# Transformer block: modulated norm, state-space mixing with attention, gated MLP

A Trainium2 kernel in Tile, and a series of changes to it. Each change is traced through the code, then its result is given.

The kernel runs one transformer block over 256 tokens of width 2048, held as two tiles of 128 rows. SP streams weight tiles into the `raw` ring, ScalarE and VectorE split each one that `ahead` loads into a float32r high and low part, and TensorE sums three products of these parts in PSUM. `u_copy` regroups the first projection into `U`, with token 4j+i on partition block i and column j, and `ssm_batch` handles each of eight 128-channel groups `m` and stores its activated output, split high and low, in `yT`. `step` interleaves these generators with the projections and attention heads; then `z` gates `yT` into `mixS`, the output projection adds to `x1`, and the gated MLP follows. Pools give each tag a fixed number of slots, and waits and slot reuse follow from the tracked accesses of each tile.

## The inputs

The reference program's inputs, by name, type and shape:

~~~text
x: float32 [1, 256, 2048]
c: float32 [1, 2048]
w_ada: float32 [1, 2048, 12288]
b_ada: float32 [1, 12288]
norm1_w: float32 [1, 2048]
w_in: float32 [1, 2048, 4096]
ssm_a_re: float32 [1, 64, 64]
ssm_a_im: float32 [1, 64, 64]
ssm_log_dt: float32 [1, 64]
ssm_b_re: float32 [1, 64, 64, 16]
ssm_b_im: float32 [1, 64, 64, 16]
ssm_c_re: float32 [1, 64, 16, 64]
ssm_c_im: float32 [1, 64, 16, 64]
ssm_d: float32 [1, 64, 16]
ssm_w_glu: float32 [1, 1024, 1024]
q_norm_w: float32 [1, 128]
k_norm_w: float32 [1, 128]
w_out: float32 [1, 2048, 2048]
norm2_w: float32 [1, 2048]
w_ffn_gate: float32 [1, 2048, 5632]
w_ffn_up: float32 [1, 2048, 5632]
w_ffn_down: float32 [1, 5632, 2048]
~~~

## The kernel

This version passes the check below. Parts that the changes do not touch are left out, as marked.

~~~python
import math
from contextlib import ExitStack
import concourse.bass as bass
import concourse.tile as tile
from concourse import mybir
F32 = mybir.dt.float32
F32R = mybir.dt.float32r
I32 = mybir.dt.int32
AF = mybir.ActivationFunctionType
ALU = mybir.AluOpType
AX = mybir.AxisListType
PSUM = bass.MemoryType.PSUM
D = 2048
HID = 5632
NB_F = HID // 512
EPS = 1e-6
LA = 1
LM = 2
NHL = 3
RAW = 6
HP = 60
NTAB = 6
NT = 3
TB = 1.2
SB = 2.2
UC = (1, 0, 1)
TPC = (0, 1)
BO = (0, 2, 4, 6, 1, 3, 5, 7)
TI = 2
TH = 1
HP2 = 1
U0 = 9
LORD = (3, 0, 1, 2)
HH = 100
NPT = 2
NEX = 1.6
NEX2 = 0.9
NDB = 7
DV = ((4, 12, 4),)
DV0 = 80
DVS = 6
GPE = ()
QN_ACT = True
NS1 = 30
NBC = 10
RATE = 1.45
LEAD = 2
COLS = {}
_w = 0
for _n, _k in (("c", 16), ("w1", 16), ("w2", 16), ("bsh1", 16), ("bsc1", 16), ("bsh2", 16), ("bsc2", 16),
               ("wq", 1), ("wk", 1), ("are", 32), ("aim", 32), ("ldt", 32), ("d", 32), ("id", 128)):
    COLS[_n] = (_w, _w + _k)
    _w += _k
NSM = _w
def body(tc, sm, tabs, bc, brow, x, wada, wg2, win, wglu, wout, wgate, wup, wdown, out):
    nc = tc.nc
    V, A, PE, G, SP = nc.vector, nc.scalar, nc.tensor, nc.gpsimd, nc.sync
    es = ExitStack()
    pool = lambda name, bufs=1, **k: es.enter_context(tc.tile_pool(name=name, bufs=bufs, **k))
    const = pool("const")
    ring = pool("ring")
    act = pool("act")
    xp = pool("xp")
    acc_p = pool("accp", space=PSUM)
    ms_p = pool("msp", space=PSUM)
    def acc(shape, name="acc"):
        return acc_p.tile(shape, F32, name=name, tag="acc", bufs=2)
    def ms(shape, name="ms"):
        return ms_p.tile(shape, F32, name=name, tag="ms", bufs=3)
    smt = const.tile([128, NSM], F32, name="smt")
    A.dma_start(smt, sm)
    xt = [xp.tile([128, D], F32, name=f"x{t}", tag="x", bufs=2) for t in range(2)]
    for t in range(2):
        A.dma_start(xt[t], x[t])
    col = lambda n: smt[:, COLS[n][0]:COLS[n][1]]
    ident = col("id")
    ones = const.tile([128, 128], F32, name="ones")
    V.memset(ones, 1.0)
    def rsqrt(pool_, v, n, tag):
        y = pool_.tile([128, n], F32, name="rsy" + tag)
        t = pool_.tile([128, n], F32, name="rst" + tag)
        V.tensor_scalar(out=y.bitcast(I32), in0=v.bitcast(I32), scalar1=1, scalar2=None, op0=ALU.arith_shift_right)
        V.tensor_scalar(out=y.bitcast(I32), in0=y.bitcast(I32), scalar1=-1, scalar2=0x5F3759DF, op0=ALU.mult, op1=ALU.add)
        for _ in range(3):
            V.tensor_tensor(out=t, in0=y, in1=y, op=ALU.mult)
            V.tensor_tensor(out=t, in0=t, in1=v, op=ALU.mult)
            V.tensor_scalar(out=t, in0=t, scalar1=-0.5, scalar2=1.5, op0=ALU.mult, op1=ALU.add)
            V.tensor_tensor(out=y, in0=y, in1=t, op=ALU.mult)
        return y
    es.enter_context(tc.manual_schedule(engines={mybir.EngineType.SP}))
    def load(src):
        raw = ring.tile([128, 2, 512], F32, name="raw", bufs=RAW)
        SP.dma_start(raw.rearrange("p k n -> p (k n)"), src)
        return raw
# ... lines 95 to 104 left out
    def ahead(n, place=None):
        while len(ready) < n and order:
            raw = load(order.pop())
            if place:
                hl = place([128, 2, 2, 512], "whl", F32R)
                hi, lo = hl[:, 0], hl[:, 1]
            else:
                hi = ring.tile([128, 2, 512], F32R, name="whi", bufs=NHL)
                lo = ring.tile([128, 2, 512], F32R, name="wlo", bufs=NHL)
            with tc.high_priority(offset=HP):
                A.copy(hi, raw)
            with tc.high_priority(offset=HP2):
                V.tensor_tensor(out=lo, in0=raw, in1=hi.bitcast(F32), op=ALU.subtract)
            ready.append((hi, lo))
    def take():
        ahead(LA)
        return ready.pop(0)
    def split(dst, src):
        A.copy(dst[:, :, 0], src)
        V.tensor_tensor(out=dst[:, :, 1], in0=src, in1=dst[:, :, 0].bitcast(F32), op=ALU.subtract)
    def mm_tok(ps, lhs, hl, j, first, last, ts_=range(2)):
        hi, lo = hl
        for t in ts_:
            for n, (a, w) in enumerate(((0, hi), (0, lo), (1, hi))):
                PE.matmul(ps[t] if type(ps) is list else ps[:, t], lhsT=lhs(a, t), rhs=w[:, j], start=first and n == 0, stop=last and n == 2)
    s1 = ExitStack()
    sp1 = lambda name, bufs=1, **k: s1.enter_context(tc.tile_pool(name=name, bufs=bufs, **k))
    p1 = sp1("p1")
    p2 = sp1("p2")
    P8 = lambda shape, name, dt=F32: p2.tile(shape, dt, name=name, tag="s8", bufs=7)
    T4 = lambda shape, name: p2.tile(shape, F32, name=name, tag="t4", bufs=2)
    T2 = lambda shape, name: p2.tile(shape, F32, name=name, tag="t2", bufs=2)
    def WK(name):
        w = p2.tile([128, 3, 512], F32, name=name, tag="wk", bufs=2)
        def part(i, *shape):
            n = math.prod(shape)
            names = "abcd"[:len(shape)]
            v = w[:, i, 0:n]
            return v.rearrange(f"p ({' '.join(names)}) -> p {' '.join(names)}", **dict(zip(names, shape)))
        return part
    cs = const.tile([128, 16], F32, name="cs")
    c7 = p1.tile([128, 16, 7], F32, name="c7")
    V.memset(c7, 0.0)
    with tc.high_priority(offset=HH):
        A.activation(cs, col("c"), AF.Tanh, scale=0.5)
        V.tensor_scalar(out=cs, in0=cs, scalar1=0.5, scalar2=0.5, op0=ALU.mult, op1=ALU.add)
        V.tensor_tensor(out=cs, in0=cs, in1=col("c"), op=ALU.mult)
        V.tensor_copy(c7[:, :, 3], cs)
    ada_ps = ms_p.tile([128, 512], F32, name="ada", bufs=1)
    V.memset(ada_ps, 0.0)
    sel = p1.tile([128, 4], F32, name="sel")
    V.reduce_sum(sel, ident.rearrange("p (q r) -> p r q", q=4)[:, 0:4], axis=AX.X)
    gcol = {n: const.tile([128, 16], F32, name=n) for n in ("g1", "sh1", "g2", "sh2")}
    gate1 = {}
    done_b = set()
    MOD = {0: ("sh1", "bsh1", None), 1: ("g1", "bsc1", "w1"), 3: ("sh2", "bsh2", None), 4: ("g2", "bsc2", "w2")}
    h_hook = []
    def EXTRA(si, n):
        if n == 0 and si < 7:
            return act, "act", 4
        if n == 1:
            return (act, "act", 4) if si < 3 else (xp, "x", 2)
    def ada_finish(parts, ev, whole=False):
        kind, g0, ng = parts[0]
        n = len(parts)
        pc = ms([128, ng, n], "adac")
        for j in range(ng):
            PE.matmul(pc[:, j], lhsT=ev[:, j * 128:(j + 1) * 128], rhs=ones[:, 0:1] if whole else sel[:, 0:n], start=True, stop=True)
        for i, (kind, g0, _) in enumerate(parts):
            cols = slice(g0, g0 + ng)
# ... lines 175 to 181 left out
    def ada_stream(sets):
        pend = None
        for si, parts in enumerate(sets):
# ... lines 185 to 194 left out
            for n, (i, h) in enumerate(steps):
# ... lines 196 to 198 left out
                for t in range(nb):
# ... lines 200 to 204 left out
                    if t == 2:
                        pr_ = home[0].tile([128, 2, 1024], F32, name="rawp", tag=home[1], bufs=home[2])
                    SP.dma_start(pr_[:, t - 2], src)
                    wts.append(pr_[:, t - 2])
                for t in reversed(range(nb)):
                    for j in range(nk):
                        kc = (h + t) * nk + j
                        q = kc % 4
                        PE.matmul(ps[32 * q:32 * q + 4, 0:w], lhsT=c7[:, kc, 3 - i:7 - i], rhs=wts[t][:, j * w:(j + 1) * w],
                                  start=q not in seen, stop=n == len(steps) - 1 and (nk == 2 or t == 0))
                        seen.add(q)
# ... lines 216 to 223 left out
            with tc.high_priority(offset=HH):
                A.copy(ev[:, 0:w], ps[:, 0:w])
            pend = (parts, ev)
            yield
# ... lines 228 to 238 left out
        for b in range(4):
            gb = g[:, b * 512:(b + 1) * 512]
            ps = ada_ps
            for h in range(8):
                wt = load(wada[8 + b, h])
                for j in range(2):
                    if b in GPE:
                        kc = 2 * h + j
                        q = kc % 4
                        PE.matmul(ps[32 * q:32 * q + 4], lhsT=c7[:, kc, 3:7], rhs=wt[:, j], start=kc < 4, stop=kc >= 12)
                        continue
                    V.scalar_tensor_tensor(out=gb, in0=wt[:, j], scalar=cs[:, 2 * h + j:2 * h + j + 1], in1=gb, op0=ALU.mult, op1=ALU.add)
# ... lines 251 to 254 left out
            pb = ms([128, 512], "adab")
            PE.matmul(pb, lhsT=ones, rhs=gb, start=True, stop=True)
            A.copy(gb, pb)
    def ada_dve():
        for kind, g0, ng in DV:
            gv = p1.tile([128, 512], F32, name="gv", tag="gv", bufs=1)
# ... lines 261 to 269 left out
            yield
            ada_finish([(kind, g0, ng)], gv, True)
    ada = ada_stream([[(0, 2 * p, 2), (1, 2 * p, 2)] for p in range(8)]
                     + [[v for v in [(k, 4 * b, 4) for b in range(4)] if v not in DV] for k in (3, 4)])
    adv = ada_dve()
    adn = [0]
    def ada_next():
        adn[0] += 1
        if adn[0] >= DV0 and adn[0] % DVS == 0:
            c = next(adv, -1.0)
            if c != -1.0:
                return c or 0.0
        return next(ada, None) or 0.0
    xnT = []
    rsx = p2.tile([128, 256], F32, name="rsx", tag="hd", bufs=1)
    def x_norm():
        ss1 = p1.tile([128, 2], F32, name="ss1")
        for h in range(2):
            xn = P8([128, 8, 256], f"xT{h}")
            for t in range(2):
                for i in range(2):
                    for k in range(4):
                        kc = h * 8 + i * 4 + k
                        PE.transpose(uacc[i][:, k, t * 128:(t + 1) * 128], xt[t][:, kc * 128:(kc + 1) * 128], ident)
                if h == 0:
                    junk = P8([128, D], "junk")
                    A.activation(junk, xt[t], AF.Square, accum_out=ss1[:, t:t + 1])
                    yield
            for i in range(2):
                (V.tensor_copy if i else A.copy)(xn[:, 4 * i:4 * i + 4], uacc[i])
            xnT.append(xn)
            yield
            if h == 0:
                with tc.high_priority(offset=HH):
# ... lines 304 to 306 left out
                    for t in range(2):
                        dg = T2([128, 128], "dgx")
                        V.tensor_scalar(out=dg, in0=ident, scalar1=rs1[:, t:t + 1], scalar2=None, op0=ALU.mult)
                        PE.matmul(rb[:, t * 128:t * 128 + 128], lhsT=ones, rhs=dg, start=True, stop=True)
                    A.copy(rsx, rb)
                yield
    def SC(n, w=32):
        return p1.tile([128, w], F32, name="ss_" + n)
    def tt(o, a, b, op):
        V.tensor_tensor(out=o, in0=a, in1=b, op=op)
    def ts(o, a, s1_, s2_, o0, o1=None):
        if o1 is None:
            V.tensor_scalar(out=o, in0=a, scalar1=s1_, scalar2=None, op0=o0)
        else:
            V.tensor_scalar(out=o, in0=a, scalar1=s1_, scalar2=s2_, op0=o0, op1=o1)
    dt_ = SC("dt"); ard = SC("ard"); th = SC("th"); tmpa = SC("ta"); tmpb = SC("tb"); tmpc = SC("tc"); tmpd = SC("td")
    pw = p1.tile([128, 5, 3, 32], F32, name="pw")
    rho4 = SC("rho4")
    el = p1.tile([128, 6, 2, 32], F32, name="el")
    bct = P8([128, 4, 32, 16], "bct")
    def s5_consts():
        MAGIC = 12582912.0
        stt = lambda o, a_, sc, b_, o0, o1: V.scalar_tensor_tensor(out=o, in0=a_, scalar=sc, in1=b_, op0=o0, op1=o1)
        def horner(o, x, cs_):
            ts(o, x, cs_[-1], None, ALU.mult)
            for c_ in cs_[-2:0:-1]:
                stt(o, o, c_, x, ALU.add, ALU.mult)
            ts(o, o, cs_[0], None, ALU.add)
        fact = math.factorial
        ki = p1.tile([128, 32], I32, name="ki")
        def vexp(o, x, kf, r):
            ts(r, x, -87.3, 88.7, ALU.max, ALU.min)
            ts(kf, r, 1.0 / math.log(2.0), MAGIC, ALU.mult, ALU.add)
            ts(kf, kf, MAGIC, None, ALU.subtract)
            for cst in (0.693359375, math.log(2.0) - 0.693359375):
                stt(r, kf, -cst, r, ALU.mult, ALU.add)
            ts(ki, kf, 127.0, 8388608.0, ALU.add, ALU.mult)
            horner(o, r, [1.0 / fact(n) for n in range(9)])
            tt(o, o, ki.bitcast(F32), ALU.mult)
            stt(o, x, -87.3, o, ALU.is_ge, ALU.mult)
# ... lines 347 to 377 left out
        def csq(ore, oim, re, im):
            tt(tmpd, re, im, ALU.mult)
            tt(dt_, im, im, ALU.mult)
            tt(ard, re, re, ALU.mult)
            tt(ore, ard, dt_, ALU.subtract)
            ts(oim, tmpd, 2.0, None, ALU.mult)
# ... lines 384 to 426 left out
    HV = ((slice(0, 64), slice(0, 16)), (slice(64, 128), slice(16, 32)))
    wv_t, te_p, rot_done = {}, {}, set()
    def te_parts(m):
        te = te_p[m // 2]
        T = te[:, 512 * (m % 2):512 * (m % 2) + 512].rearrange("p (q r c) -> p q r c", q=4, r=4)
        E = te[:, 1024:2048].rearrange("p (e q j) -> p e q j", e=2, q=8)
        return T, E[:, :, 4 * (m % 2):4 * (m % 2) + 4]
    def ssm_rot(mp):
        if mp == 2:
            te = xp.tile([128, D], F32, name="te", tag="x", bufs=2)
        else:
            te = p2.tile([128, D], F32, name="te", tag="te", bufs=2)
        te_p[mp] = te
        E = te[:, 1024:2048].rearrange("p (e q j) -> p e q j", e=2, q=8)
# ... lines 441 to 458 left out
    def ssm_tables(m):
# ... lines 460 to 468 left out
        T, _ = te_parts(m)
# ... lines 470 to 478 left out
        for e in range(2):
            Bb = Bm[:, e].unsqueeze(2).to_broadcast([128, 4, 3, 16])
            for dst, r in ((ta, 0), (tb, 1)):
                pb = pw[:, 1:4, r, pr].rearrange("p k q -> p q k").unsqueeze(3).to_broadcast([128, 4, 3, 16])
                tt(dst[:, e], pb, Bb, ALU.mult)
        tt(dn[:, :, 0, 0:3], ta[:, 0, :, ::-1], tb[:, 1, :, ::-1], ALU.subtract)
        tt(dn[:, :, 1, 0:3], ta[:, 1, :, ::-1], tb[:, 0, :, ::-1], ALU.add)
        for e in range(2):
            A.copy(dn[:, :, e, 3], Bm[:, e])
        for ps_, cs_ in HV:
            A.copy(wst[ps_, :, :, :, cs_].rearrange("p q e i c -> p (q e i) c"), dn[ps_].rearrange("p q e i c -> p (q e i) c"))
            for e in range(2):
                A.copy(c0[ps_, :, e, cs_], Cm[ps_, e])
        yield 1.6
        va, vb = wk(0, 2, 4, 4, 16), wk(1, 2, 4, 4, 16)
        for e in range(2):
            Cb = Cm[:, e].unsqueeze(2).to_broadcast([128, 4, 4, 16])
            for dst, r in ((va, 0), (vb, 2)):
                pb = pw[:, 1:5, r, pr].rearrange("p k q -> p q k").unsqueeze(3).to_broadcast([128, 4, 4, 16])
                tt(dst[:, e], pb, Cb, ALU.mult)
        yield 1.4
        for h in range(2):
            ps = ms([128, 4, 128], "wtp")
            for q2 in range(2):
                for e in range(2):
                    PE.transpose(ps[:, q2 * 2 + e], wst[:, h * 2 + q2, e].rearrange("p i c -> p (i c)"), ident)
            A.copy(wv[:, 0, 2 * h:2 * h + 2].rearrange("p q e i c -> p (q e) (i c)"), ps)
        pk = ms([128, 128], "pk")
        for e in range(2):
            for Q in range(4):
                PE.matmul(pk[32 * Q:32 * Q + 32], lhsT=c0[:, Q, e], rhs=wst[:, Q, e].rearrange("p i c -> p (i c)"), start=e == 0,
                          stop=e == 1, tile_position=(0, 32 * Q))
        A.copy(kT, pk)
        pk2 = ms([128, 128], "pk2")
        PE.transpose(pk2, kT, ident)
        A.copy(T[:, :, 3], pk2.rearrange("p (q c) -> p q c", q=4))
        G.memset(T[:, :, 0:3], 0.0)
        tt(dn[:, :, 0], va[:, 0], vb[:, 1], ALU.subtract)
        tt(dn[:, :, 1], va[:, 1], vb[:, 0], ALU.add)
        for ps_, cs_ in HV:
            A.copy(Vt[ps_, :, :, :, cs_].rearrange("p q e i c -> p (q e i) c"), dn[ps_].rearrange("p q e i c -> p (q e i) c"))
        yield 0.7
        for Q in range(4):
            V.scalar_tensor_tensor(out=T[96:128, Q, 3], in0=ident[96:128, 96:128], scalar=col("d")[96:128, 4 * m + Q:4 * m + Q + 1],
                                   in1=T[96:128, Q, 3], op0=ALU.mult, op1=ALU.add)
        for i in range(3):
            A.copy(T[32 * i:32 * i + 32, :, 2], T[32 * i + 32:32 * i + 64, :, 3])
        A.copy(T[0:64, :, 1], T[64:128, :, 3])
        A.copy(T[0:32, :, 0], T[96:128, :, 3])
        yield 0.5
    uacc = [acc([128, 4, 256], f"uacc{i}") for i in range(2)]
# ... lines 530 to 532 left out
    def make_h(p):
        with tc.high_priority(offset=HH):
            make_h_(p)
    def make_h_(p):
        if p % 2 == 0:
            hT.append(act.tile([128, 4, 2, 256], F32R, name="hT", tag="act", bufs=4))
        tmp = T2([128, 2, 256], "htmp")
        for k in range(2):
# ... lines 541 to 545 left out
            A.activation(h[:, 0], tmp[:, k], AF.Identity, bias=sh)
            V.scalar_tensor_tensor(out=h[:, 1], in0=tmp[:, k], scalar=sh, in1=h[:, 0].bitcast(F32), op0=ALU.add, op1=ALU.subtract)
        units.append(u_units(p, hT[-1][:, p % 2 * 2:p % 2 * 2 + 2]))
    h_hook.append(make_h)
    def u_units(p, h):
        for b in range(2):
            hl = take()
            for j in range(2):
                kc = p * 2 + j
                for c in range(4):
                    w = slice(c * 128, c * 128 + 128)
                    for n, (wt, a) in enumerate(((hl[0], 0), (hl[0], 1), (hl[1], 0))):
                        PE.matmul(uacc[b][:, c], lhsT=wt[:, j, w], rhs=h[:, j, a], start=(kc == 0 and n == 0 and c % 2 == 0),
                                  stop=(kc == 15 and n == 2), skip_group_check=True)
                    if c % 2:
                        yield
# ... lines 562 to 564 left out
        for j in range(2):
            kc = p * 2 + j
            mm_tok(q0, lambda a, t: h[:, j, a, t * 128:(t + 1) * 128], hl, j, kc == 0, kc == 15)
            yield
    def unit():
        while units:
            try:
                next(units[0])
                return
            except StopIteration:
                units.pop(0)
    def start():
        a, b = x_norm(), s5_consts()
        while next(a, 0) is None:
            next(b, None)
            yield
        yield
        yield from b
    def tabs_early():
        yield from st_
        for m in range(NTAB):
            if m % 2 == 0:
                while m == 4 and len(hT) < 4:
                    yield
                yield from ssm_rot(m // 2)
            yield from ssm_tables(m)
    st_ = start()
    tab_gen = tabs_early()
    U_ = []
    def u_copy(b):
        if not U_:
            U_.append(xp.tile([128, 8, 4, 64], F32, name="U", tag="x", bufs=2))
        U = U_[0]
        for Q in range(4):
            for i in range(4):
                src = uacc[b][32 * Q:32 * Q + 32].rearrange("p m (j i) -> p m i j", i=4)[:, :, i]
                (A.copy if UC[(Q * 4 + i) % 3] else V.tensor_copy)(U[32 * i:32 * i + 32, 4 * b:4 * b + 4, Q], src)
    debt = [0.0]
    def tab_step(budget):
        debt[0] = max(debt[0] - budget, -budget)
        if debt[0] < 0:
            c_ = next(tab_gen, None)
            debt[0] += c_ or 0.0
# ... lines 608 to 623 left out
    while units:
# ... lines 625 to 627 left out
        unit()
    yT = [P8([128, 4, 2, 256], f"yT{i}", F32R) for i in range(2)]
    U = U_[0]
    def ssm_batch(m):
        while m // 2 not in rot_done:
            yield None
        wv = wv_t[m]
        Vt = wv[:, 1]
        T, E = te_parts(m)
        S = ms([128, 2, 4, 64], "S")
        for Q in range(4):
            for e in range(2):
                PE.matmul(S[:, e, Q], lhsT=wv[:, 0, Q, e].rearrange("p i c -> p (i c)"), rhs=U[:, m, Q], start=True, stop=True)
        wk = WK("wks")
        a, b, s = (wk(i, 2, 4, 64) for i in range(3))
        A.copy(s, S)
        yield 0.0
        Er = E[:, 0].unsqueeze(1).to_broadcast([128, 2, 4, 64])
        Ei = E[:, 1].unsqueeze(1).to_broadcast([128, 2, 4, 64])
        tt(a, s, Er, ALU.mult)
        tt(b, s, Ei, ALU.mult)
        tt(s[:, 0], a[:, 0], b[:, 1], ALU.add)
        tt(s[:, 1], a[:, 1], b[:, 0], ALU.subtract)
        yield 2.0
        g, a2, b2 = a, b, s
        for e in range(2):
            for Q in range(4):
                V.tensor_tensor_scan(out=g[:, e, Q], data0=rho4[:, 4 * m + Q:4 * m + Q + 1].to_broadcast([128, 64]), data1=s[:, e, Q],
                                     initial=0.0, op0=ALU.mult, op1=ALU.add)
        yield 1.1
        tt(a2, g, Er, ALU.mult)
        tt(b2, g, Ei, ALU.mult)
        hp = g
        V.memset(hp[:, :, :, 0:1], 0.0)
        tt(hp[:, 0, :, 1:64], a2[:, 0, :, 0:63], b2[:, 1, :, 0:63], ALU.subtract)
        tt(hp[:, 1, :, 1:64], a2[:, 1, :, 0:63], b2[:, 0, :, 0:63], ALU.add)
        yield 2.0
        yield None
        y = ms([128, 4, 64], "y")
        for Q in range(4):
            yq = y[32 * Q:32 * Q + 32]
            for r in range(4):
                PE.matmul(yq[:, r], lhsT=T[:, Q, r], rhs=U[:, m, Q], start=r == 0, stop=False, skip_group_check=True,
                          tile_position=(0, 32 * Q))
            for r in range(4):
                for e in range(2):
                    PE.matmul(yq[:, r], lhsT=Vt[:, Q, e, r], rhs=hp[:, e, Q], start=False, stop=e == 1, skip_group_check=True,
                              tile_position=(0, 32 * Q))
        ysb, t1 = wk(1, 64, 4), wk(2, 64, 4)
        A.copy(ysb, y.rearrange("p r j -> p j r"))
        A.activation(t1, ysb, AF.Square)
        yield 0.0
        ts(t1, t1, 0.044715, 1.0, ALU.mult, ALU.add)
        tt(t1, t1, ysb, ALU.mult)
        A.activation(t1, t1, AF.Tanh, scale=math.sqrt(2.0 / math.pi))
        yield 0.6
        V.scalar_tensor_tensor(out=ysb, in0=t1, scalar=1.0, in1=ysb, op0=ALU.add, op1=ALU.mult)
        dst = yT[m // 4][:, m % 4]
        yf = ysb.rearrange("p j r -> p (j r)")
        A.mul(dst[:, 0], yf, 0.5)
        V.scalar_tensor_tensor(out=dst[:, 1], in0=yf, scalar=0.5, in1=dst[:, 0].bitcast(F32), op0=ALU.mult, op1=ALU.subtract)
        done_b.add(m)
        yield 0.7
    dct = p1.tile([128, 2, 384], F32, name="dct")
    G.dma_start(dct.rearrange("p a n -> p (a n)"), tabs)
    wqs = p1.tile([128, 1], F32, name="wqs")
    ts(wqs, col("wq"), 128.0 ** -0.5, None, ALU.mult)
    vt = xp.tile([128, 2, 2, 512], F32, name="vt", tag="x", bufs=2)
    qkT, mixA = {}, {}
    def qk_post(b, which, ps):
        psv = [(ps[t] if type(ps) is list else ps[:, t]).rearrange("p (h e) -> p h e", h=4) for t in range(2)]
        ssq = p2.tile([128, 8], F32, name="ssq", bufs=2)
        for k in range(8):
            junk = T2([128, 128], "qsq")
            A.activation(junk, psv[k // 4][:, k % 4], AF.Square, accum_out=ssq[:, k:k + 1])
        yield 0.0
        ts(ssq, ssq, 1.0 / 128, EPS, ALU.mult, ALU.add)
        r = rsqrt(p2, ssq, 8, "q")
        yield 2.3
        qn = T4([128, 8, 128], "qn")
        if QN_ACT:
            for k in range(8):
                A.mul(qn[:, k], psv[k // 4][:, k % 4], r[:, k:k + 1])
            yield 0.0
        else:
            for t in range(2):
                tt(qn[:, 4 * t:4 * t + 4], psv[t], r[:, 4 * t:4 * t + 4].unsqueeze(2).to_broadcast([128, 4, 128]), ALU.mult)
            yield 1.2
        if which == 0:
            qkT[b] = P8([128, 2, 4, 256], "qkT")
        for hh in range(2):
            tp = ms([128, 2, 256], "qtp")
            for h2 in range(2):
                for t in range(2):
                    PE.transpose(tp[:, h2, t * 128:(t + 1) * 128], qn[:, t * 4 + hh * 2 + h2], ident)
            A.activation(qkT[b][:, which, 2 * hh:2 * hh + 2], tp, AF.Copy, scale=(wqs if which == 0 else col("wk"))[:, 0:1])
        yield 0.0
    vdone = []
    def v_post(b, ps):
        while not done_b.issuperset(range(6)):
            yield None
        A.copy(vt[:, b], ps)
        vdone.append(b)
        yield 0.0
    def head(b, h):
# ... lines 733 to 735 left out
        S = ms([128, 384], "sc")
        PE.matmul(S[:, 0:128], lhsT=q[:, 0:128], rhs=k[:, 0:128], start=True, stop=True)
        PE.matmul(S[:, 128:384], lhsT=q[:, 128:256], rhs=k, start=True, stop=True)
        yield 0.0
        if b == 1 and h % 2:
            wk = WK("wkh")
            sb, e = wk(0, 384), wk(1, 384)
        else:
            hd = p2.tile([128, 2, 384], F32, name="hd", bufs=1)
            sb, e = hd[:, 0], hd[:, 1]
        V.scalar_tensor_tensor(out=sb, in0=dct[:, 0], scalar=2.0 ** -(4 * b + h + 1), in1=S, op0=ALU.mult, op1=ALU.add)
        st = p2.tile([128, 4], F32, name="ast", bufs=3)
# ... lines 748 to 759 left out
        for t in range(2):
            A.mul(e[:, parts[t]], sb[:, parts[t]], st[:, 2 + t:3 + t])
        yield 0.8
        tp = ms([128, 384], "ptp")
        PE.transpose(tp[:, 0:128], e[:, 0:128], ident)
        PE.transpose(tp[:, 128:256], e[:, 128:256], ident)
        PE.transpose(tp[:, 256:384], e[:, 256:384], ident)
        pT = sb
        A.copy(pT, tp)
        yield 0.0
        while b not in vdone:
            yield None
        o = ms([128, 256], "ao")
        hs = slice(h * 128, h * 128 + 128)
        PE.matmul(o, lhsT=vt[:, b, 0, hs], rhs=pT[:, 0:256], start=True, stop=False)
        PE.matmul(o[:, 128:256], lhsT=vt[:, b, 1, hs], rhs=pT[:, 256:384], start=False, stop=True)
        yield 0.0
        A.copy(mixA[b][:, h, 0], o)
        V.tensor_tensor(out=mixA[b][:, h, 1], in0=o, in1=mixA[b][:, h, 0].bitcast(F32), op=ALU.subtract)
        yield 0.4
    lanes = [[], [], [], []]
    turn = [0]
    nstep = [0]
    def one(ln):
        while ln:
            try:
                return next(ln[0])
            except StopIteration:
                ln.pop(0)
        return None
    def flush(which):
        while any(lanes[i] for i in which):
            for i in which:
                one(lanes[i])
    def step(budget=SB):
        nstep[0] += 1
        debt[0] = max(debt[0] - budget, -budget)
        pace = lambda n: int(min(n, NS1) * NEX + max(n - NS1, 0) * NEX2)
        for _ in range(pace(nstep[0]) - pace(nstep[0] - 1)):
            debt[0] += ada_next()
        turn[0] ^= 1
        live = [{0: turn[0], 1: 1 - turn[0], 2: 2, 3: 3}[i] for i in LORD] * LM
        stop = set()
        for k in live:
            if debt[0] < 0 and k not in stop:
                c_ = one(lanes[k])
                if c_ is None:
                    stop.add(k)
                else:
                    debt[0] += c_
# ... lines 810 to 816 left out
    for b in range(2):
        for which, blk in ((0, 2 + b), (1, 4 + b), (2, 6 + b)):
# ... lines 819 to 822 left out
            for hf in range(8):
                hl = take()
                for j in range(2):
                    kc = hf * 2 + j
                    mm_tok(ps, lambda a, t: hT[kc // 4][:, kc % 4, a, t * 128:(t + 1) * 128], hl, j, kc == 0, kc == 15)
                step()
            if which < 2:
                lanes[3].append(qk_post(b, which, ps))
            else:
                lanes[3].append(v_post(b, ps))
                for h in range(4):
                    lanes[2 + h % 2 * b].append(head(b, h))
    mix = []
    flush([0, 1])
    for nb in range(2):
        z = acc([128, 4, 256], "z")
        for hf in range(4):
            hl = take()
            for j in range(2):
                kc = hf * 2 + j
                for c in range(4):
                    w = slice(c * 128, c * 128 + 128)
                    for n, (wt, a) in enumerate(((hl[0], 0), (hl[0], 1), (hl[1], 0))):
                        PE.matmul(z[:, c], lhsT=wt[:, j, w], rhs=yT[kc // 4][:, kc % 4, a], start=(kc == 0 and n == 0 and c % 2 == 0),
                                  stop=(kc == 7 and n == 2), skip_group_check=True)
            step()
        th_ = T4([128, 4, 256], "zth")
        A.activation(th_, z, AF.Tanh, scale=0.5)
        yy = T4([128, 4, 256], "zy")
        tt(yy, yT[nb][:, :, 0].bitcast(F32), yT[nb][:, :, 1].bitcast(F32), ALU.add)
        V.scalar_tensor_tensor(out=yy, in0=th_, scalar=1.0, in1=yy, op0=ALU.add, op1=ALU.mult)
        mt = act.tile([128, 4, 2, 256], F32R, name="mixS", tag="act", bufs=4)
        A.mul(mt[:, :, 0], yy, 0.5)
        V.scalar_tensor_tensor(out=mt[:, :, 1], in0=yy, scalar=0.5, in1=mt[:, :, 0].bitcast(F32), op0=ALU.mult, op1=ALU.subtract)
        mix.append(mt)
    x1 = [xp.tile([128, D], F32, name=f"x1{t}", tag="x", bufs=2) for t in range(2)]
    ss2 = const.tile([128, 2, 4], F32, name="ss2")
    def wout_part(ps, nb, hfs):
        for hf in hfs:
            hl = take()
            for j in range(2):
                kc = hf * 2 + j
                src = mix[kc // 4]
                mm_tok(ps, lambda a, t: src[:, kc % 4, a, t * 128:(t + 1) * 128], hl, j, kc == 0, kc == 15)
            step()
    def wout_post(ps, nb, t):
        ns = slice(nb * 512, nb * 512 + 512)
        tmp = T2([128, 512], "xg")
        tt(tmp, ps[t] if type(ps) is list else ps[:, t], gate1["t"][:, ns], ALU.mult)
        tt(x1[t][:, ns], tmp, x1[t][:, ns], ALU.add)
        j2 = T2([128, 512], "xsq")
        A.activation(j2, x1[t][:, ns], AF.Square, accum_out=ss2[:, t, nb:nb + 1])
    x1T = []
    def x1_turn(nb, ts_=range(2)):
        if nb % 2 == 0 and ts_[0] == 0:
            x1T.append(P8([128, 8, 256], "x1T"))
        for k2 in range(2):
            n = len(ts_) * 128
            tp = ms([128, 2, n], "xtp")
            for k in range(2):
                c0 = nb * 512 + (k2 * 2 + k) * 128
                for i, t in enumerate(ts_):
                    PE.transpose(tp[:, k, i * 128:(i + 1) * 128], x1[t][:, c0:c0 + 128], ident)
            kl = (nb % 2) * 4 + k2 * 2
            A.copy(x1T[nb // 2][:, kl:kl + 2, ts_[0] * 128:ts_[0] * 128 + n], tp)
    ps0 = acc([128, 2, 512], "wo")
    wout_part(ps0, 0, range(0, 4))
# ... lines 890 to 913 left out
    v2 = const.tile([128, 2], F32, name="v2")
# ... lines 915 to 919 left out
    h2T = [act.tile([128, 4, 2, 256], F32R, name="h2T", tag="act", bufs=4) for _ in range(4)]
    rsb = [ms([128, 128], "rsb0"), ada_ps[:, 0:128]]
    def norm2(t):
        v, y, u = (const.tile([128, 1], F32, name=f"n2{n}{t}") for n in "vyu")
# ... lines 924 to 936 left out
        dg = p2.tile([128, 128], F32, name="dg", tag="hd", bufs=1)
        ts(dg, ident, y, 1.0 / f, ALU.mult, ALU.mult)
        PE.matmul(rsb[t], lhsT=ones, rhs=dg, start=True, stop=True)
    def h2_prep(kc, ts_):
        c = slice(ts_[0] * 128, ts_[-1] * 128 + 128)
        h = h2T[kc // 4][:, kc % 4, :, c]
        f = T2([128, len(ts_) * 128], "h2f")
        V.scalar_tensor_tensor(out=f, in0=x1T[kc // 8][:, kc % 8, c], scalar=gcol["g2"][:, kc:kc + 1],
                               in1=rsb[ts_[0]] if len(ts_) == 1 else rsw, op0=ALU.mult, op1=ALU.mult)
        yield
        A.activation(h[:, 0], f, AF.Identity, bias=gcol["sh2"][:, kc:kc + 1])
        V.scalar_tensor_tensor(out=h[:, 1], in0=f, scalar=gcol["sh2"][:, kc:kc + 1], in1=h[:, 0].bitcast(F32), op0=ALU.add,
                               op1=ALU.subtract)
        yield
    def preps(t):
        for kc in range(0, 2 * LEAD, 2):
            a, b = h2_prep(kc, [t]), h2_prep(kc + 1, [t])
            for _ in a:
                next(b)
                yield
            next(b, None)
    def last_mm(t):
        for i, hl in enumerate(hls):
            for j in range(2):
                kc = (8 - NT + i) * 2 + j
                mm_tok(ps, lambda a, t: mix[kc // 4][:, kc % 4, a, t * 128:(t + 1) * 128], hl, j, False, kc == 15, [t])
    last_mm(0)
    wout_post(ps, 3, 0)
# ... lines 965 to 979 left out
    rsw = p2.tile([128, 256], F32, name="rsw", tag="hd", bufs=1)
    for t in range(2):
        A.copy(rsw[:, t * 128:t * 128 + 128], rsb[t])
    for kc in range(2 * LEAD, 16):
        for _ in h2_prep(kc, [0, 1]):
# ... lines 985 to 987 left out
    f1 = s2.enter_context(tc.tile_pool(name="f1", bufs=1, reuse_waits="tile"))
    aT = []
    gate2 = f1.tile([128, D], F32, name="gate2")
# ... lines 991 to 993 left out
    def g2step():
        if not g2q:
            return
        b, k = g2q.pop(0)
        wt = load(wg2[b, k]).rearrange("p k n -> p (k n)")
        g = gate2[:, b * 1024:(b + 1) * 1024]
        V.scalar_tensor_tensor(out=g, in0=wt, scalar=cs[:, k:k + 1], in1=g, op0=ALU.mult, op1=ALU.add)
    def g2fin():
        for j in range(4):
            pb = ms([128, 512], "g2b")
            PE.matmul(pb, lhsT=ones, rhs=gate2[:, j * 512:(j + 1) * 512], start=True, stop=True)
            A.copy(gate2[:, j * 512:(j + 1) * 512], pb)
    turn_q = []
    def turn_a():
        while turn_q:
            nb, sg = turn_q.pop()
            if nb < NB_F - 1:
                at = f1.tile([128, 4, 2, 256], F32R, name="aT", tag="aT", bufs=NB_F - 1)
            else:
                at = act.tile([128, 4, 2, 256], F32R, name="aT", tag="act", bufs=4)
            for k2 in range(2):
                tp = ms([128, 2, 256], "atp")
                for k in range(2):
                    for t in range(2):
                        PE.transpose(tp[:, k, t * 128:(t + 1) * 128], sg[:, t, (k2 * 2 + k) * 128:(k2 * 2 + k + 1) * 128], ident)
                split(at[:, 2 * k2:2 * k2 + 2], tp)
            aT.append(at)
    for nb in range(NB_F):
        pss = []
        for wsrc in (wgate, wup):
# ... lines 1024 to 1026 left out
            for t in range(2):
                for i, hl in enumerate(hls):
                    for j in range(2):
                        kc = i * 2 + j
                        mm_tok(ps, lambda a, t: h2T[kc // 4][:, kc % 4, a, t * 128:(t + 1) * 128], hl, j, kc == 0, False, [t])
            for hf in range(lead, 8):
                hl = take()
                for j in range(2):
                    kc = hf * 2 + j
                    mm_tok(ps, lambda a, t: h2T[kc // 4][:, kc % 4, a, t * 128:(t + 1) * 128], hl, j, kc == 0, kc == 15)
                if hf == TH:
                    turn_a()
# ... lines 1039 to 1041 left out
            if len(pss) == 1:
                sg = f1.tile([128, 2, 512], F32, name="sg", tag="sg", bufs=2)
# ... lines 1044 to 1048 left out
    NL = 2
    def dn_mm(ps, hls, hf0, ts_):
        for i, hl in enumerate(hls):
            for j in range(2):
                kc = (hf0 + i) * 2 + j
                mm_tok(ps, lambda a, t: aT[kc // 4][:, kc % 4, a, t * 128:(t + 1) * 128], hl, j, kc == 0, kc == 43, ts_)
    def dn_post(ps, nb, t, np_):
        o = f1.tile([128, 512], F32, name="o", tag="sg", bufs=2)
        w = 512 // np_
        for i in range(np_):
            c, ns = slice(i * w, i * w + w), slice(nb * 512 + i * w, nb * 512 + i * w + w)
            tt(o[:, c], ps[t][:, c] if type(ps) is list else ps[:, t, c], gate2[:, ns], ALU.mult)
            tt(o[:, c], o[:, c], x1[t][:, ns], ALU.add)
            A.dma_start(out[t, :, ns], o[:, c])
# ... lines 1063 to 1078 left out
def layout(inputs):
# ... lines 1080 to 1082 left out
    def tiles(w):
        K, N = w.shape
        return ca(w.reshape(K // 256, 2, 128, N // 512, 512).transpose(3, 0, 2, 1, 4).reshape(N // 512, K // 256, 128, 1024))
# ... lines 1086 to 1088 left out
    parts = {"c": colv(f("c")[0]), "w1": colv(f("norm1_w")[0]), "w2": colv(f("norm2_w")[0]),
# ... lines 1090 to 1093 left out
             "d": np.tile(f("ssm_d")[0].reshape(32, 32).T, (4, 1)),
# ... lines 1095 to 1113 left out
def program(arrays):
    import concourse.bacc as bacc
    nc = bacc.Bacc("TRN2", target_bir_lowering=False, num_devices=1)
    aps = {k: nc.dram_tensor(k, v.shape, F32, kind="ExternalInput").ap() for k, v in arrays.items()}
    out = nc.dram_tensor("out", (2, 128, D), F32, kind="ExternalOutput").ap()
    with tile.TileContext(nc) as tc:
        body(tc, out=out, **aps)
    return nc
def kernel(**inputs):
    from concourse.bass_utils import run_bass_kernel_spmd as run
    arrays = layout(inputs)
    nc = program(arrays)
    r = run(nc, [arrays], core_ids=[0])
    return r.results[0]["out"].reshape(1, 256, D)
~~~

## The check

Each version is built for the chip and then run in the instruction-level simulator with its race detector on. The run must end, and the outputs must be finite and agree with the reference within bounds. A version can fail by a data race (a PSUM bank conflict among them), a semaphore race, a deadlock, NaN or inf, wrong values, a read of memory that it has not written, or a refusal by the build. The simulator fills memory that was never written with NaN and refuses most reads of bytes that still belong to an earlier tile. Tile gives a tile its slot at its first write; tiles of one tag take their slots in the order in which the code first writes them, while other ready work may be reordered; a deadlock over slots is found when the kernel is built.

## Change 1, to the kernel above

~~~diff
--- before.py
+++ after.py
@@ -61,6 +61,7 @@
     ring = pool("ring")
     act = pool("act")
     xp = pool("xp")
+    dram = pool("dram", space=bass.MemoryType.DRAM)
     acc_p = pool("accp", space=PSUM)
     ms_p = pool("msp", space=PSUM)
     def acc(shape, name="acc"):
@@ -141,6 +142,7 @@
             names = "abcd"[:len(shape)]
             v = w[:, i, 0:n]
             return v.rearrange(f"p ({' '.join(names)}) -> p {' '.join(names)}", **dict(zip(names, shape)))
+        part.w = w
         return part
     cs = const.tile([128, 16], F32, name="cs")
     c7 = p1.tile([128, 16, 7], F32, name="c7")
@@ -665,16 +667,12 @@
         yield None
         y = ms([128, 4, 64], "y")
         for Q in range(4):
-            yq = y[32 * Q:32 * Q + 32]
-            for r in range(4):
-                PE.matmul(yq[:, r], lhsT=T[:, Q, r], rhs=U[:, m, Q], start=r == 0, stop=False, skip_group_check=True,
-                          tile_position=(0, 32 * Q))
-            for r in range(4):
-                for e in range(2):
-                    PE.matmul(yq[:, r], lhsT=Vt[:, Q, e, r], rhs=hp[:, e, Q], start=False, stop=e == 1, skip_group_check=True,
-                              tile_position=(0, 32 * Q))
-        ysb, t1 = wk(1, 64, 4), wk(2, 64, 4)
-        A.copy(ysb, y.rearrange("p r j -> p j r"))
+            PE.matmul(y[:, Q], lhsT=T[:, Q].rearrange("p r c -> p (r c)"), rhs=U[:, m, Q], start=Q == 0, stop=False, skip_group_check=True)
+            for e in range(2):
+                PE.matmul(y[:, Q], lhsT=Vt[:, Q, e].rearrange("p r c -> p (r c)"), rhs=hp[:, e, Q], start=False, stop=e == 1,
+                          skip_group_check=True)
+        ysb, t1 = wk(2, 4, 64), wk(1, 4, 64)
+        A.copy(ysb, y)
         A.activation(t1, ysb, AF.Square)
         yield 0.0
         ts(t1, t1, 0.044715, 1.0, ALU.mult, ALU.add)
@@ -682,10 +680,14 @@
         A.activation(t1, t1, AF.Tanh, scale=math.sqrt(2.0 / math.pi))
         yield 0.6
         V.scalar_tensor_tensor(out=ysb, in0=t1, scalar=1.0, in1=ysb, op0=ALU.add, op1=ALU.mult)
-        dst = yT[m // 4][:, m % 4]
-        yf = ysb.rearrange("p j r -> p (j r)")
-        A.mul(dst[:, 0], yf, 0.5)
-        V.scalar_tensor_tensor(out=dst[:, 1], in0=yf, scalar=0.5, in1=dst[:, 0].bitcast(F32), op0=ALU.mult, op1=ALU.subtract)
+        hi, lo = wk(0, 4, 64), wk(1, 4, 64)
+        A.mul(hi.bitcast(F32R), ysb, 0.5)
+        V.scalar_tensor_tensor(out=lo.bitcast(F32R), in0=ysb, scalar=0.5, in1=hi, op0=ALU.mult, op1=ALU.subtract)
+        yd = dram.tile([4, 32, 2, 4, 64], F32R, name="yd", tag="yd", bufs=4)
+        G.dma_start(yd.rearrange("r c a q j -> (r c) a (q j)"), wk.w[:, 0:2, 0:256].bitcast(F32R))
+        dst = yT[m // 4][:, m % 4].rearrange("p a (r j) -> p a r j", r=4)
+        for Q in range(4):
+            G.dma_start(dst[32 * Q:32 * Q + 32], yd[:, :, :, Q].rearrange("r c a j -> c a r j"))
         done_b.add(m)
         yield 0.7
     dct = p1.tile([128, 2, 384], F32, name="dct")
@@ -847,9 +849,13 @@
                                   stop=(kc == 7 and n == 2), skip_group_check=True)
             step()
         th_ = T4([128, 4, 256], "zth")
-        A.activation(th_, z, AF.Tanh, scale=0.5)
+        nat = lambda v: v.rearrange("p m (r j) -> p m j r", r=4)
+        tq = lambda v: v.rearrange("p m (j r) -> p m j r", r=4)
+        for c in range(4):
+            A.activation(tq(th_)[:, c], nat(z)[:, c], AF.Tanh, scale=0.5)
         yy = T4([128, 4, 256], "zy")
-        tt(yy, yT[nb][:, :, 0].bitcast(F32), yT[nb][:, :, 1].bitcast(F32), ALU.add)
+        for c in range(4):
+            tt(tq(yy)[:, c], nat(yT[nb][:, :, 0].bitcast(F32))[:, c], nat(yT[nb][:, :, 1].bitcast(F32))[:, c], ALU.add)
         V.scalar_tensor_tensor(out=yy, in0=th_, scalar=1.0, in1=yy, op0=ALU.add, op1=ALU.mult)
         mt = act.tile([128, 4, 2, 256], F32R, name="mixS", tag="act", bufs=4)
         A.mul(mt[:, :, 0], yy, 0.5)
~~~

`ssm_batch` now computes `y` with partitions ordered (r c), sends the halves through a DRAM tile `yd` into `yT`, and the gate code reorders columns when it reads `z` and `yT`. Two things are to be checked: whether the `yd` round trip gives `yT` the partitions and (r j) columns that its readers assume, and whether `hi` and `lo` overwrite `wk` parts 0 and 1 only after their last reads.

The stationary operand `T[:, Q].rearrange("p r c -> p (r c)")` puts output (r, c) on partition 32r+c, and `y[:, Q]` puts it in columns 64Q+j. Only `Q == 0` starts: the Trainium skill's PSUM page says this clears the bank's bits on every quadrant written, here all four, so Q = 1 to 3 overwrite their own columns first and then accumulate.

`hi` and `lo` are 256-column (q j) views, which the first DMA stores as `yd[r, c, a, q, j]`. DMA Q moves `yd[r, c, a, Q, j]` to partition 32Q+c, column 64r+j. `u_copy` uses the same channel partition, so the `z` matmuls pair rows correctly. `z` inherits the (r j) columns; `nat` reads 64r+j and `tq` writes token 4j+r.

Part 0 is `hp`, last read by the `rhs=hp[:, e, Q]` matmuls. `A.copy(ysb, y)` needs them all, and `hi` needs `ysb`. Part 1 is `t1`, last read by the instruction that rewrites `ysb`, which `lo` also reads. `ysb` sits in part 2, untouched by both writes.

Verdict: it passes the check.

Result: the version passed the check.

## Change 2, to the kernel above

~~~diff
--- before.py
+++ after.py
@@ -61,6 +61,7 @@
     ring = pool("ring")
     act = pool("act")
     xp = pool("xp")
+    dram = pool("dram", space=bass.MemoryType.DRAM)
     acc_p = pool("accp", space=PSUM)
     ms_p = pool("msp", space=PSUM)
     def acc(shape, name="acc"):
@@ -847,9 +848,13 @@
                                   stop=(kc == 7 and n == 2), skip_group_check=True)
             step()
         th_ = T4([128, 4, 256], "zth")
-        A.activation(th_, z, AF.Tanh, scale=0.5)
+        nat = lambda v: v.rearrange("p m (r j) -> p m j r", r=4)
+        tq = lambda v: v.rearrange("p m (j r) -> p m j r", r=4)
+        for c in range(4):
+            A.activation(tq(th_)[:, c], nat(z)[:, c], AF.Tanh, scale=0.5)
         yy = T4([128, 4, 256], "zy")
-        tt(yy, yT[nb][:, :, 0].bitcast(F32), yT[nb][:, :, 1].bitcast(F32), ALU.add)
+        for c in range(4):
+            tt(tq(yy)[:, c], nat(yT[nb][:, :, 0].bitcast(F32))[:, c], nat(yT[nb][:, :, 1].bitcast(F32))[:, c], ALU.add)
         V.scalar_tensor_tensor(out=yy, in0=th_, scalar=1.0, in1=yy, op0=ALU.add, op1=ALU.mult)
         mt = act.tile([128, 4, 2, 256], F32R, name="mixS", tag="act", bufs=4)
         A.mul(mt[:, :, 0], yy, 0.5)
~~~

The change adds a DRAM pool and makes the gate code read `z` and `yT` through `nat` and write `th_` and `yy` through `tq`, one `c` at a time. Two things are to be checked: whether the four slices write all of `th_` and `yy` before their use, and whether the columns that `ssm_batch` stores in `yT` have the (r j) order that `nat` names.

`th_` and `yy` are `[128, 4, 256]`. Each `tq(th_)[:, c]` or `tq(yy)[:, c]` is 64 by 4, which is all 256 columns of chunk c, and `for c in range(4)` covers the four chunks. The `V.scalar_tensor_tensor` that multiplies them comes afterwards and reads these same tiles, so it is ordered behind all eight writes. The first place holds, and the new pool holds no tile.

`ssm_batch` fills `ysb` through `y.rearrange("p r j -> p j r")` and flattens it by `"p j r -> p (j r)"`, so `yT` column 4j+r holds token 4j+r, the numbering that `u_copy` takes from `uacc`. `z` uses `yT` as `rhs` and keeps those columns.

`nat` splits the columns as (r j): its element (j, r) is column 64r+j, hence token 64r+j, and `tq` stores it at 4j+r. Column 1 receives token 64 and column 4 receives token 1. The indices agree only for j = 21r, four columns of 256. `mixS` therefore carries gated values of other tokens, and `wout_part` sums their products into the wrong rows.

Verdict: it gives wrong values.

Result: the version gave wrong values.

~~~text
output 0 (1, 256, 2048): relative error 6.544e-01 (under 2e-2 is asked for); farthest at (0, 150, 1869): -17.262861251831055 for -134.9452362060547
~~~

## Change 3, on top of change 1

~~~diff
--- before.py
+++ after.py
@@ -667,12 +667,16 @@
         yield None
         y = ms([128, 4, 64], "y")
         for Q in range(4):
-            PE.matmul(y[:, Q], lhsT=T[:, Q].rearrange("p r c -> p (r c)"), rhs=U[:, m, Q], start=Q == 0, stop=False, skip_group_check=True)
-            for e in range(2):
-                PE.matmul(y[:, Q], lhsT=Vt[:, Q, e].rearrange("p r c -> p (r c)"), rhs=hp[:, e, Q], start=False, stop=e == 1,
-                          skip_group_check=True)
-        ysb, t1 = wk(2, 4, 64), wk(1, 4, 64)
-        A.copy(ysb, y)
+            yq = y[32 * Q:32 * Q + 32]
+            for r in range(4):
+                PE.matmul(yq[:, r], lhsT=T[:, Q, r], rhs=U[:, m, Q], start=r == 0, stop=False, skip_group_check=True,
+                          tile_position=(0, 32 * Q))
+            for r in range(4):
+                for e in range(2):
+                    PE.matmul(yq[:, r], lhsT=Vt[:, Q, e, r], rhs=hp[:, e, Q], start=False, stop=e == 1, skip_group_check=True,
+                              tile_position=(0, 32 * Q))
+        ysb, t1 = wk(1, 64, 4), wk(2, 64, 4)
+        A.copy(ysb, y.rearrange("p r j -> p j r"))
         A.activation(t1, ysb, AF.Square)
         yield 0.0
         ts(t1, t1, 0.044715, 1.0, ALU.mult, ALU.add)
~~~

`ssm_batch` goes back to per-`r` matmuls into 32-partition slices of `y` and to a (j r) `ysb`, while the path through `yd` and the gate code's reordering stay. Two things are to be checked: whether `hi` and `lo` match the shape and `wk` part of the `ysb` they read, and whether partitions and columns of `hi` and `lo` have the (r c), (q j) order that `yd` names.

`ysb` is `wk(1, 64, 4)` and `t1` is `wk(2, 64, 4)`, while `hi` and `lo` are `wk(0, 4, 64)` and `wk(1, 4, 64)`. All are contiguous runs of 256 elements per partition, so element n pairs with element n. `lo` lies on `ysb` itself, but `hi` has already been formed from it, and each element of `lo` is computed from the element at its own address. The counts and the overwrite at the first place do no damage.

The matmuls write `yq = y[32 * Q:32 * Q + 32]`, so partition 32Q+c holds channel 32Q+c, and the copy into `ysb` gives column 4j+r, the token. `hi` and `lo` inherit this layout. The first DMA nevertheless labels partitions (r c) and columns (q j): channel group Q lands at index r = Q, and token t at q = t // 64, j = t % 64.

The second DMAs exchange q and r. `yT` partition 32Q+c, column 64r+j then holds channel 32r+c at token 64Q+j. Partition 32, column 0 gets channel 0 of token 64, where channel 32 of token 0 belongs. Both `z` and `yy` are computed from these misplaced values.

Verdict: it gives wrong values.

Result: the version gave wrong values.

~~~text
output 0 (1, 256, 2048): relative error 6.834e-01 (under 2e-2 is asked for); farthest at (0, 133, 1596): -109.17523193359375 for 18.35609245300293
~~~

## Change 4, on top of change 1

~~~diff
--- before.py
+++ after.py
@@ -680,14 +680,10 @@
         A.activation(t1, t1, AF.Tanh, scale=math.sqrt(2.0 / math.pi))
         yield 0.6
         V.scalar_tensor_tensor(out=ysb, in0=t1, scalar=1.0, in1=ysb, op0=ALU.add, op1=ALU.mult)
-        hi, lo = wk(0, 4, 64), wk(1, 4, 64)
-        A.mul(hi.bitcast(F32R), ysb, 0.5)
-        V.scalar_tensor_tensor(out=lo.bitcast(F32R), in0=ysb, scalar=0.5, in1=hi, op0=ALU.mult, op1=ALU.subtract)
-        yd = dram.tile([4, 32, 2, 4, 64], F32R, name="yd", tag="yd", bufs=4)
-        G.dma_start(yd.rearrange("r c a q j -> (r c) a (q j)"), wk.w[:, 0:2, 0:256].bitcast(F32R))
-        dst = yT[m // 4][:, m % 4].rearrange("p a (r j) -> p a r j", r=4)
-        for Q in range(4):
-            G.dma_start(dst[32 * Q:32 * Q + 32], yd[:, :, :, Q].rearrange("r c a j -> c a r j"))
+        dst = yT[m // 4][:, m % 4]
+        yf = ysb.rearrange("p j r -> p (j r)")
+        A.mul(dst[:, 0], yf, 0.5)
+        V.scalar_tensor_tensor(out=dst[:, 1], in0=yf, scalar=0.5, in1=dst[:, 0].bitcast(F32), op0=ALU.mult, op1=ALU.subtract)
         done_b.add(m)
         yield 0.7
     dct = p1.tile([128, 2, 384], F32, name="dct")
~~~

The path through `yd` is removed and `ysb` is split straight into `yT`, while the (r c) matmuls into `y` and the gate code's reordering stay. Two things are to be checked: whether the columns of `yf` have the (r j) order that `nat` reads, and whether each partition of `yT` holds the channel that the `z` matmuls pair with the weight rows from `take`.

`ysb` is `wk(2, 4, 64)`, copied straight from `y`, whose matmuls write `y[:, Q]`. Its two free axes are therefore Q and j. The names in `ysb.rearrange("p j r -> p (j r)")` move nothing: they flatten the axes, and `yf` column 64Q+j holds channel group Q at step j. `nat` reads column 64r+j as token 4j+r, so it takes Q for r. The first place fails.

The stationary operand `T[:, Q].rearrange("p r c -> p (r c)")` puts results on partition 32r+c, and `dst` is written on those same partitions. `u_copy` reads channel group Q from `uacc[b][32 * Q:32 * Q + 32]`, and `d` is indexed by `4 * m + Q`, so channel 32Q+c of chunk m belongs on partition 32Q+c. The second place fails too.

Together, partition 32r+c, column 64Q+j holds channel 32Q+c at token 4j+r but is used as channel 32r+c at token 4j+Q. Only blocks with r = Q are right. In each chunk, a `z` column sums one group of 32 channels at four tokens against weight rows for 128 channels, and `yy` reads the same exchanged values.

Verdict: it gives wrong values.

Result: the version gave wrong values.

~~~text
output 0 (1, 256, 2048): relative error 6.274e-01 (under 2e-2 is asked for); farthest at (0, 222, 1869): 63.58064270019531 for -64.25465393066406
~~~
